# Filling the pad column of the compressed-key operands before the compressed-attention score matmuls

A Trainium2 kernel in raw Bass, reviewed for correctness before it was run.

## The reference

~~~python
import jax, jax.numpy as jnp
from jax import lax
import numpy as np
D_MODEL = 1024
BATCH = 1
SEQ = 256
DEPTH = 2
N_A_LAYERS = DEPTH // 2
N_B_LAYERS = DEPTH - N_A_LAYERS
N_DENSE = (DEPTH + 1) // 2
N_MOE = DEPTH // 2
RMS_EPS = 1e-6
A_HEADS = 4
A_INNER = D_MODEL
A_HEAD_DIM = A_INNER // A_HEADS
A_CONV = 4
A_CHUNK = 64
B_HEADS = 16
B_HEAD_DIM = D_MODEL // B_HEADS
B_KV_GROUPS = 4
B_REP = B_HEADS // B_KV_GROUPS
CMP_LEN = 32
CMP_STRIDE = 16
CMP_HIDDEN = 256
SEL_BLOCK = 64
SEL_TOPN = 16
WINDOW = 512
NSA_Q_BLOCK = 32
FORCED_SCORE = 1e4
FFN_DENSE = 2816
N_EXPERTS = 8
TOP_K = 2
FFN_EXPERT = 3584
FFN_TOKEN_BLOCK = 128
kernel_name = "yoco_mlstm_nsa_moe_block"
def rmsnorm(x, g):
    xf = x.astype(jnp.float32)
    y = xf * lax.rsqrt(jnp.mean(xf * xf, axis=-1, keepdims=True) + RMS_EPS) * g.astype(jnp.float32)
    return y.astype(x.dtype)
def alibi_slopes(n):
    return jnp.asarray(np.power(2.0, -8.0 * np.arange(1, n + 1) / n).astype(np.float32))
def safe_softmax(s):
    m = jnp.max(s, axis=-1, keepdims=True)
    m = jnp.where(jnp.isfinite(m), m, 0.0)
    e = jnp.exp(s - m)
    d = jnp.sum(e, axis=-1, keepdims=True)
    return e / jnp.where(d > 0, d, 1.0)
def causal_dwconv(x, w):
    K = w.shape[0]
    T = x.shape[1]
    xp = jnp.pad(x, ((0, 0), (K - 1, 0), (0, 0)))
    y = xp[:, 0:T] * w[0]
    for j in range(1, K):
        y = y + xp[:, j:j + T] * w[j]
    return y
def _mlstm_chunk(carry, inp):
    c, n, m = carry
    q, k, v, log_i, log_f = inp
    L = q.shape[2]
    causal = jnp.tril(jnp.ones((L, L), dtype=bool))
    b = jnp.cumsum(log_f, axis=-1)
    d = jnp.where(causal, b[..., :, None] - b[..., None, :] + log_i[..., None, :], -jnp.inf)
    inter = b + m[..., None]
    m_t = jnp.maximum(inter, jnp.max(d, axis=-1))
    w_intra = jnp.exp(d - m_t[..., None])
    w_inter = jnp.exp(inter - m_t)
    s = jnp.einsum('bhtd,bhsd->bhts', q, k) * w_intra
    num = jnp.einsum('bhts,bhsd->bhtd', s, v) + w_inter[..., None] * jnp.einsum('bhvk,bhtk->bhtv', c, q)
    den = jnp.sum(s, axis=-1) + w_inter * jnp.einsum('bhk,bhtk->bht', n, q)
    h = num / jnp.maximum(jnp.abs(den), jnp.exp(-m_t))[..., None]
    b_last = b[..., -1]
    g = b_last[..., None] - b + log_i
    m_new = jnp.maximum(b_last + m, jnp.max(g, axis=-1))
    a_prev = jnp.exp(b_last + m - m_new)
    a_s = jnp.exp(g - m_new[..., None])
    c_new = a_prev[..., None, None] * c + jnp.einsum('bhsv,bhsk->bhvk', v * a_s[..., None], k)
    n_new = a_prev[..., None] * n + jnp.einsum('bhs,bhsk->bhk', a_s, k)
    return (c_new, n_new, m_new), h
def mlstm_mixer(h, w_in, b_gate, conv_w, g_out, w_out):
    B, T, _ = h.shape
    f32 = jnp.float32
    proj = h @ w_in
    qk = causal_dwconv(proj[..., :2 * A_INNER], conv_w)
    q = qk[..., :A_INNER]
    k = qk[..., A_INNER:]
    v = proj[..., 2 * A_INNER:3 * A_INNER]
    o = proj[..., 3 * A_INNER:4 * A_INNER]
    gl = (proj[..., 4 * A_INNER:] + b_gate).astype(f32)
    log_i = gl[..., :A_HEADS]
    log_f = jax.nn.log_sigmoid(gl[..., A_HEADS:])
    nc = T // A_CHUNK
    def to_chunks(a):
        return a.astype(f32).reshape(B, nc, A_CHUNK, A_HEADS, A_HEAD_DIM).transpose(1, 0, 3, 2, 4)
    def gate_chunks(a):
        return a.reshape(B, nc, A_CHUNK, A_HEADS).transpose(1, 0, 3, 2)
    qc = to_chunks(q)
    kc = to_chunks(k) * (A_HEAD_DIM ** -0.5)
    vc = to_chunks(v)
    init = (jnp.zeros((B, A_HEADS, A_HEAD_DIM, A_HEAD_DIM), f32),
            jnp.zeros((B, A_HEADS, A_HEAD_DIM), f32),
            jnp.zeros((B, A_HEADS), f32))
    _, hc = lax.scan(_mlstm_chunk, init, (qc, kc, vc, gate_chunks(log_i), gate_chunks(log_f)))
    hs = hc.transpose(1, 0, 3, 2, 4).reshape(B, T, A_HEADS, A_HEAD_DIM)
    hs = hs * lax.rsqrt(jnp.mean(hs * hs, axis=-1, keepdims=True) + RMS_EPS)
    hs = hs.reshape(B, T, A_INNER) * g_out.astype(f32) * jax.nn.sigmoid(o.astype(f32))
    return hs.astype(h.dtype) @ w_out
def nsa_shared_kv(hkv, w_kv, cmp_pos, cmp_w1, cmp_w2):
    B, T, _ = hkv.shape
    G, Dh = B_KV_GROUPS, B_HEAD_DIM
    kv = (hkv @ w_kv).reshape(B, T, 6, G, Dh)
    n_cmp = (T - CMP_LEN) // CMP_STRIDE + 1
    idx = np.arange(n_cmp)[:, None] * CMP_STRIDE + np.arange(CMP_LEN)[None, :]
    blk = kv[:, idx, :2]
    blk = blk + cmp_pos[None, None, :, :, None, :]
    blk = blk.transpose(0, 3, 4, 1, 2, 5).reshape(B, 2, G, n_cmp, CMP_LEN * Dh)
    hid = jax.nn.silu(jnp.einsum('bcgnf,cfh->bcgnh', blk, cmp_w1))
    kvc = jnp.einsum('bcgnh,chd->bcgnd', hid, cmp_w2)
    n_sel = T // SEL_BLOCK
    k_slc = kv[:, :, 2].transpose(0, 2, 1, 3).reshape(B, G, n_sel, SEL_BLOCK, Dh)
    v_slc = kv[:, :, 3].transpose(0, 2, 1, 3).reshape(B, G, n_sel, SEL_BLOCK, Dh)
    pad = ((0, 0), (0, 0), (WINDOW, 0), (0, 0))
    k_win = jnp.pad(kv[:, :, 4].transpose(0, 2, 1, 3), pad)
    v_win = jnp.pad(kv[:, :, 5].transpose(0, 2, 1, 3), pad)
    return (kvc[:, 0], kvc[:, 1], k_slc, v_slc, k_win, v_win)
def nsa_mixer(h, shared, w_q, b_gate, w_out):
    k_cmp, v_cmp, k_slc, v_slc, k_win, v_win = shared
    B, T, _ = h.shape
    G, R, Dh = B_KV_GROUPS, B_REP, B_HEAD_DIM
    HD = B_HEADS * Dh
    f32 = jnp.float32
    scale = Dh ** -0.5
    proj = h @ w_q
    q = proj[..., :HD].reshape(B, T, G, R, Dh).transpose(0, 2, 3, 1, 4)
    gates = jax.nn.sigmoid((proj[..., HD:] + b_gate).astype(f32))
    gates = gates.reshape(B, T, G, R, 3).transpose(0, 2, 3, 1, 4)
    slopes = alibi_slopes(B_HEADS).reshape(G, R)
    sl5 = slopes[None, :, :, None, None]
    sl6 = slopes[None, :, :, None, None, None]
    n_cmp = k_cmp.shape[2]
    n_sel = k_slc.shape[2]
    n_top = min(SEL_TOPN, n_sel)
    cmp_end = jnp.arange(n_cmp) * CMP_STRIDE + (CMP_LEN - 1)
    ci = np.arange(n_cmp)[:, None] * CMP_STRIDE
    sj = np.arange(n_sel)[None, :] * SEL_BLOCK
    overlap = jnp.asarray(((ci < sj + SEL_BLOCK) & (ci + CMP_LEN > sj)).astype(np.float32))
    blk_j = jnp.arange(n_sel)
    bi = jnp.arange(B)[:, None, None, None]
    gi = jnp.arange(G)[None, :, None, None]
    QB = NSA_Q_BLOCK
    def block_fn(iq):
        t0 = iq * QB
        tpos = t0 + jnp.arange(QB)
        qb = lax.dynamic_slice_in_dim(q, t0, QB, axis=3)
        gb = lax.dynamic_slice_in_dim(gates, t0, QB, axis=3)
        dist_c = (tpos[:, None] - cmp_end[None, :]).astype(f32)
        s_c = jnp.einsum('bgrqd,bgcd->bgrqc', qb, k_cmp).astype(f32) * scale - sl5 * dist_c
        p_cmp = safe_softmax(jnp.where(dist_c >= 0, s_c, -jnp.inf))
        o_cmp = jnp.einsum('bgrqc,bgcd->bgrqd', p_cmp, v_cmp)
        imp = jnp.einsum('bgrqc,cj->bgqj', p_cmp, overlap)
        cur = tpos // SEL_BLOCK
        forced = (blk_j[None, :] == 0) | (blk_j[None, :] == cur[:, None]) | (blk_j[None, :] == cur[:, None] - 1)
        valid = blk_j[None, :] * SEL_BLOCK <= tpos[:, None]
        imp = jnp.where(forced[None, None], FORCED_SCORE, imp)
        imp = jnp.where(valid[None, None], imp, -jnp.inf)
        _, idx = lax.top_k(imp, n_top)
        ks = k_slc[bi, gi, idx]
        vs = v_slc[bi, gi, idx]
        kpos = idx[..., None] * SEL_BLOCK + jnp.arange(SEL_BLOCK)
        dist_s = (tpos[:, None, None] - kpos).astype(f32)
        s_s = jnp.einsum('bgrqd,bgqnkd->bgrqnk', qb, ks).astype(f32) * scale - sl6 * dist_s[:, :, None]
        s_s = jnp.where((dist_s >= 0)[:, :, None], s_s, -jnp.inf).reshape(B, G, R, QB, n_top * SEL_BLOCK)
        p_s = safe_softmax(s_s)
        o_slc = jnp.einsum('bgrqk,bgqkd->bgrqd', p_s, vs.reshape(B, G, QB, n_top * SEL_BLOCK, Dh))
        kw = lax.dynamic_slice_in_dim(k_win, t0, WINDOW + QB, axis=2)
        vw = lax.dynamic_slice_in_dim(v_win, t0, WINDOW + QB, axis=2)
        spos = t0 - WINDOW + jnp.arange(WINDOW + QB)
        dist_w = tpos[:, None] - spos[None, :]
        mask_w = (dist_w >= 0) & (dist_w < WINDOW) & (spos[None, :] >= 0)
        s_w = jnp.einsum('bgrqd,bgkd->bgrqk', qb, kw).astype(f32) * scale - sl5 * dist_w.astype(f32)
        p_w = safe_softmax(jnp.where(mask_w, s_w, -jnp.inf))
        o_win = jnp.einsum('bgrqk,bgkd->bgrqd', p_w, vw)
        return gb[..., 0:1] * o_cmp + gb[..., 1:2] * o_slc + gb[..., 2:3] * o_win
    outs = lax.map(block_fn, jnp.arange(T // QB))
    o = outs.transpose(1, 0, 4, 2, 3, 5).reshape(B, T, HD)
    return o.astype(h.dtype) @ w_out
def token_block_map(fn, x):
    B, T, D = x.shape
    nb = T // FFN_TOKEN_BLOCK
    xb = x.reshape(B, nb, FFN_TOKEN_BLOCK, D).transpose(1, 0, 2, 3).reshape(nb, B * FFN_TOKEN_BLOCK, D)
    yb = lax.map(fn, xb)
    return yb.reshape(nb, B, FFN_TOKEN_BLOCK, D).transpose(1, 0, 2, 3).reshape(B, T, D)
def swiglu_dense(h, w_gu, w_down):
    def fn(t):
        gu = t @ w_gu
        return (jax.nn.silu(gu[..., :FFN_DENSE]) * gu[..., FFN_DENSE:]) @ w_down
    return token_block_map(fn, h)
def moe_swiglu(h, w_router, w_gu, w_down):
    def fn(t):
        logits = (t @ w_router).astype(jnp.float32)
        top_v, top_i = lax.top_k(logits, TOP_K)
        top_w = jax.nn.softmax(top_v, axis=-1)
        gate = jnp.sum(jax.nn.one_hot(top_i, N_EXPERTS, dtype=jnp.float32) * top_w[..., None], axis=1)
        gu = jnp.einsum('nd,edf->nef', t, w_gu)
        act = jax.nn.silu(gu[..., :FFN_EXPERT]) * gu[..., FFN_EXPERT:] * gate[..., None].astype(t.dtype)
        return jnp.einsum('nef,efd->nd', act, w_down)
    return token_block_map(fn, h)
def setup_inputs(seed: int = 0) -> dict:
    key = jax.random.key(seed)
    ks = jax.random.split(key, 24)
    f32 = jnp.float32
    def nrm(k, shape, s):
        return jax.random.normal(k, shape, f32) * s
    D = D_MODEL
    HD = B_HEADS * B_HEAD_DIM
    GD = B_KV_GROUPS * B_HEAD_DIM
    i_bias = nrm(ks[4], (N_A_LAYERS, A_HEADS), 0.1)
    f_bias = jnp.linspace(3.0, 6.0, A_HEADS, dtype=f32)[None, :] + nrm(ks[5], (N_A_LAYERS, A_HEADS), 0.1)
    return {
        "x": nrm(ks[0], (BATCH, SEQ, D), 1.0),
        "norm_mix": 1.0 + nrm(ks[1], (DEPTH, D), 0.02),
        "norm_ffn": 1.0 + nrm(ks[2], (DEPTH, D), 0.02),
        "a_w_in": nrm(ks[3], (N_A_LAYERS, D, 4 * A_INNER + 2 * A_HEADS), D ** -0.5),
        "a_b_gate": jnp.concatenate([i_bias, f_bias], axis=-1),
        "a_conv": nrm(ks[6], (N_A_LAYERS, A_CONV, 2 * A_INNER), A_CONV ** -0.5),
        "a_norm_h": 1.0 + nrm(ks[7], (N_A_LAYERS, A_INNER), 0.02),
        "a_w_out": nrm(ks[8], (N_A_LAYERS, A_INNER, D), A_INNER ** -0.5),
        "norm_kv": 1.0 + nrm(ks[9], (D,), 0.02),
        "b_w_kv": nrm(ks[10], (D, 6 * GD), D ** -0.5),
        "b_cmp_pos": nrm(ks[11], (CMP_LEN, 2, B_HEAD_DIM), 0.02),
        "b_cmp_w1": nrm(ks[12], (2, CMP_LEN * B_HEAD_DIM, CMP_HIDDEN), (CMP_LEN * B_HEAD_DIM) ** -0.5),
        "b_cmp_w2": nrm(ks[13], (2, CMP_HIDDEN, B_HEAD_DIM), CMP_HIDDEN ** -0.5),
        "b_w_q": nrm(ks[14], (N_B_LAYERS, D, HD + 3 * B_HEADS), D ** -0.5),
        "b_b_gate": nrm(ks[15], (N_B_LAYERS, 3 * B_HEADS), 0.02),
        "b_w_out": nrm(ks[16], (N_B_LAYERS, HD, D), HD ** -0.5),
        "f_w_gu": nrm(ks[17], (N_DENSE, D, 2 * FFN_DENSE), D ** -0.5),
        "f_w_down": nrm(ks[18], (N_DENSE, FFN_DENSE, D), FFN_DENSE ** -0.5),
        "m_router": nrm(ks[19], (N_MOE, D, N_EXPERTS), D ** -0.5),
        "m_w_gu": nrm(ks[20], (N_MOE, N_EXPERTS, D, 2 * FFN_EXPERT), D ** -0.5),
        "m_w_down": nrm(ks[21], (N_MOE, N_EXPERTS, FFN_EXPERT, D), FFN_EXPERT ** -0.5),
        "norm_final": 1.0 + nrm(ks[22], (D,), 0.02),
    }
def reference(x, norm_mix, norm_ffn, a_w_in, a_b_gate, a_conv, a_norm_h, a_w_out, norm_kv, b_w_kv,
              b_cmp_pos, b_cmp_w1, b_cmp_w2, b_w_q, b_b_gate, b_w_out, f_w_gu, f_w_down,
              m_router, m_w_gu, m_w_down, norm_final):
    shared = None
    for i in range(DEPTH):
        if i < N_A_LAYERS:
            x = x + mlstm_mixer(rmsnorm(x, norm_mix[i]), a_w_in[i], a_b_gate[i], a_conv[i],
                                a_norm_h[i], a_w_out[i])
        else:
            if i == N_A_LAYERS:
                shared = nsa_shared_kv(rmsnorm(x, norm_kv), b_w_kv, b_cmp_pos, b_cmp_w1, b_cmp_w2)
            j = i - N_A_LAYERS
            x = x + nsa_mixer(rmsnorm(x, norm_mix[i]), shared, b_w_q[j], b_b_gate[j], b_w_out[j])
        hf = rmsnorm(x, norm_ffn[i])
        if i % 2 == 0:
            x = x + swiglu_dense(hf, f_w_gu[i // 2], f_w_down[i // 2])
        else:
            x = x + moe_swiglu(hf, m_router[i // 2], m_w_gu[i // 2], m_w_down[i // 2])
    return rmsnorm(x, norm_final)
_drawn_inputs = setup_inputs
def setup_inputs(seed=0):
    import zlib
    import numpy as np
    out = dict(_drawn_inputs(seed))
    spreads = {}
    factors = {'norm_kv': 2.724, 'b_cmp_pos': 3.321, 'b_b_gate': 5.025, 'norm_final': 2.824}
    for name, (base, spread) in spreads.items():
        noise = np.random.default_rng([zlib.crc32(name.encode()), seed]).standard_normal(out[name].shape)
        drawn = base * np.exp(spread * noise) if base else spread * noise
        out[name] = __import__('jax').numpy.asarray(drawn.astype(out[name].dtype))
    for name, factor in factors.items():
        out[name] = (out[name] * factor).astype(out[name].dtype)
    return out
~~~

## The kernel before

This version read memory that it had not written, or went out of bounds:

~~~text
RuntimeError: Attempt to read data for sbuf tensor kc_hi_128 (id: 85) accessed memory that's partially uninitialized
~~~

Parts that the change does not touch are left out, as marked.

~~~python
import concourse.bass as bass
from concourse import mybir
from contextlib import ExitStack
P = 128
D, T = 1024, 256
NT, KD = T // P, D // P
HA, DA = 4, 256
HB, DB, G, R = 16, 64, 4, 4
NC_, CL, CS = 15, 32, 16
CH = 256
FD, NE, FE = 2816, 8, 3584
EPS = 1e-6
NEG = -1e30
ORDER = [(t, g) for half in (0, 2) for t in (1, 0) for g in (half, half + 1)]
FIRST_T = ORDER[0][0]
SLOT = 2048
RAW, SPLIT = 7, 4
UP_SLOTS, DOWN_SLOTS = 28, 14
JOB_SLOTS = UP_SLOTS + DOWN_SLOTS
PAIRS, PAIRS_MAX = NE // 2, NE // 2 + 4
CAP_B = 64
COLS = 2 * PAIRS_MAX + 2
XW = 2 * 16 * G * NC_ + 12
XM = G * NC_ + 12
AHEAD = 3
SC = 4
TURN = 4
C_GAIN = 0
C_CONV = C_GAIN + 56
C_BIF = C_CONV + 64
C_BG = C_BIF + 2
C_POS = C_BG + 48
C_W2 = C_POS + 32
C_WS = C_W2 + 256
WS = 72
C_END = C_WS + KD * WS
def trunk(nc, x, packed, wts, moe, norm_ffn1, norm_final, out):
    F32, FR, I32 = mybir.dt.float32, mybir.dt.float32r, mybir.dt.int32
    ALU, ACT, AX = mybir.AluOpType, mybir.ActivationFunctionType, mybir.AxisListType
# ... lines 40 to 130 left out
    cmx, _ = sb("cmx", [P, 2, HB])
    kc_hi, _ = sb("kc_hi", [P, G, 16], FR)
    kc_lo, _ = sb("kc_lo", [P, G, 16], FR)
    big8, _ = sb("big8", [P, 2, NT * NE * NE], F32, dcb_at)
    rt, _ = sb("rt", [P, 16, NT * NE])
# ... lines 136 to 141 left out
    B = [ctx.enter_context(nc.psum_tensor(f"bank{i}", [P, 512], F32)) for i in range(8)]
    def sem(name):
        return ctx.enter_context(nc.semaphore(name))
# ... lines 145 to 169 left out
    s_hid, s_hidt, s_hidc = sem("hidden_ready"), sem("hidden_transposed"), sem("hidden_t_copied")
    s_w2, s_kc = sem("compressed"), sem("compressed_copied")
    s_qc, s_ql, s_kl, s_kcl = sem("q_hi_ready"), sem("q_lo_ready"), sem("k_lo_ready"), sem("compressed_lo_ready")
    s_ng, s_ngb, s_nge = sem("nsa_gates"), sem("nsa_gates_biased"), sem("nsa_gates_exp")
# ... lines 174 to 191 left out
    Q_SLOT = (57, 58, 63, 64)
# ... lines 193 to 346 left out
    def _(act):
# ... lines 348 to 377 left out
                for k in (2 * b, 2 * b + 1):
                    ins = a(ht_hi[:, k, t * P:(t + 1) * P], B[banks[b]][:, (k % 2) * P:(k % 2 + 1) * P], ACT.Copy,
                            scale=pk[:, C_GAIN + 8 * gain + k:C_GAIN + 8 * gain + k + 1])
                ins.then_inc(s_hth, 1)
        def ht_high(p, gain, base, dst=ht_hi, banks=(0, 1, 2, 3)):
            for b in range(4):
                act.wait_ge(s_xt, base + b + 1)
                if p == 4:
                    act.wait_ge(s_htl, 24 + 2 * b + 2)
                for k in (2 * b, 2 * b + 1):
                    a(dst[:, k, :], B[banks[b]][:, (k % 2) * 256:(k % 2) * 256 + 256], ACT.Copy,
                      scale=pk[:, C_GAIN + 8 * gain + k:C_GAIN + 8 * gain + k + 1]).then_inc(s_hth, 1)
        squares(0)
        act.wait_ge(s_pk, 16)
        split_to(0)
        ht_high(0, 0, 0)
        a(ws_hi[:, :, 0:WS], pk[:, C_WS:C_END].rearrange("p (k n) -> p k n", k=KD), ACT.Copy).then_inc(s_wshi, 1)
        def softplus():
            act.wait_ge(s_lnx, 1)
            a(rows[:, 2, :], rows[:, 2, :], ACT.Exp, scale=-1.0).then_inc(s_ac, 1)
            act.wait_ge(s_ac, 1)
            a(rows[:, 2, :], rows[:, 2, :], ACT.Ln, bias=consts[0:4, 1:2]).then_inc(s_lnd, 1)
        def em_rows():
            act.wait_ge(s_rows, 1)
            a(rows[:, 7, :], rows[:, 6, :], ACT.Exp, scale=-1.0).then_inc(s_rows, 1)
            act.wait_ge(s_cols, 1)
            a(small[:, 16:32], B[5][:, 0:16], ACT.Copy).then_inc(s_colc, 1)
        for s in range(8):
            split_to(s + AHEAD)
            act.wait_ge(s_used, QK0 + s + 1)
            for b in (0, 1):
                blk = 2 * s + b
                a(qk[:, blk, :], conv_bank(s, b)[:, 0:T], ACT.Copy,
                  scale=pk[:, C_CONV + 4 * blk + 3:C_CONV + 4 * blk + 4]).then_inc(s_qka, 1)
            if s == 1:
                softplus()
            if s == 3:
                em_rows()
        split_to(V0 + AHEAD)
        for h in range(HA):
            act.wait_ge(s_arg, 2 * h + 2)
            act.wait_ge(s_colc, 1)
            a(wd[:, h, 0:T], wd[:, h, 0:T], ACT.Exp, bias=small[:, 16 + h:17 + h]).then_inc(s_wd, 1)
            a(wd[:, h, T:384], wd[:, h, T:384], ACT.Exp, bias=small[:, 20 + h:21 + h]).then_inc(s_wd, 1)
        for c in range(2):
            split_to(V0 + 2 * c + 1 + AHEAD)
            for t in range(NT):
                tile_ready(act, s_v, c, t, V0 + 2 * c + 1)
                a(va[:, t, 2 * c:2 * c + 2, 0:DA], B[2 + t - 2 * c][:, :].rearrange("p (h d) -> p h d", h=2),
                  ACT.Copy).then_inc(s_vc, 1)
        def o_gate(c):
            for t in range(NT):
                tile_ready(act, s_o, c, t, O0 + 2 * c + 1)
                a(og[:, t, c * 512:(c + 1) * 512], B[2 + t - 2 * c][:, :], ACT.Sigmoid).then_inc(s_oc, 1)
        def head_out(h):
            act.wait_ge(s_den, h + 1)
            for t in range(NT):
                a(xn[:, t, h * DA:(h + 1) * DA], num_banks(h)[t][:, 0:DA], ACT.Copy,
                  scale=stats[:, 52 + t:53 + t]).then_inc(s_hs, 1)
            for t in range(NT):
                act.wait_ge(s_hs, 2 * h + t + 1)
                col = 36 + 4 * (h // 2) + 2 * (h % 2) + t
                a(wd[:, h, 0:DA], xn[:, t, h * DA:(h + 1) * DA], ACT.Square,
                  accum_out=stats[:, col:col + 1]).then_inc(s_hq, 1)
                act.wait_ge(s_hq, 2 * h + t + 1)
        for h in range(HA):
            if h == 3:
                head_out(3)
            split_to(O0 + h + AHEAD)
            if h == 2:
                o_gate(0)
            if h < 3:
                head_out(h)
        split_to(WO0 + AHEAD - 1)
        o_gate(1)
        tile_high(0, 1, 4, (2, 3, 6, 7))
        tile_high(1, 1, 4, (0, 1, 2, 3))
        split_to(FF0 + 1)
        tile_high(0, 2, 12, (0, 1, 2, 3))
        square(1, 0, 0)
        tile_high(1, 2, 12, (4, 5, 6, 7), (0, 1))
        split_to(FF0 + 2)
        tile_high(1, 2, 12, (4, 5, 6, 7), (2, 3))
        square(1, 1, 0)
        def act_high(bank, dst, n):
            act.wait_ge(s_tp, n)
            a(dst, bank, ACT.Copy).then_inc(s_tph, 1)
        def dense_high(c):
            for b in range(2 if c < 5 else 1):
                act_high(B[4 + b][:, :], at_hi[:, (4 * c + 2 * b) * T:(4 * c + 2 * b + 2) * T], 2 * c + b + 1)
        for c in range(6):
            n = FF0 + 4 * c
            width = 512 if c < 5 else 256
            split_to(n + (1 if c < 5 else 0) + AHEAD)
            for t in range(NT):
                tile_ready(act, s_g, c, t, n + (1 if c < 5 else 0))
                if c:
                    act.wait_ge(s_mul, 2 * c)
                act.wait_ge(s_rstd, NT + t + 1)
                a(sg[:, t, 0:width], B[t][:, 0:width], ACT.Silu, scale=stats[:, 6 + t:7 + t]).then_inc(s_silu, 1)
            if c:
                dense_high(c - 1)
            split_to(n + (3 if c < 5 else 1) + AHEAD)
        dense_high(5)
        split_to(KV0 - 1 + AHEAD)
        squares(2, 4)
        ht_high(3, 3, 20, hk_hi)
        ht_high(4, 4, 20)
        for i in range(4):
            split_to(KV0 + i + AHEAD)
            act.wait_ge(s_used, KV0 + i + 1)
            bank = B[4 + i % 2]
            lower = bank[0:64, :].rearrange("p (b t) -> p b t", b=2)
            if i < 2:
                a(ct[0:64, i, 0::2, :], lower, ACT.Copy).then_inc(s_kva, 1)
                a(ct[64:128, i, 0::2, 0:T - 1], lower[:, :, 1:T], ACT.Copy).then_inc(s_kva, 1)
            else:
                a(kt_hi[0:64, i - 2, 0::2, :], lower, ACT.Copy).then_inc(s_kva, 1)
                a(kt_hi[64:128, i - 2, 0::2, :], lower, ACT.Copy).then_inc(s_kva, 1)
            if i == 2:
                act.wait_ge(s_xf, 2)
                act.wait_ge(s_const, 3)
                a(xc_hi[:], xf[:], ACT.Copy).then_inc(s_xch, 1)
        def q_copied(i):
            split_to(Q_SLOT[i] + AHEAD)
            act.wait_ge(s_used, Q_SLOT[i] + 1)
            for odd in range(2):
                a(queries(i, odd, slice(0, 64)), B[i % 2][64 * odd:64 * odd + 64, :].rearrange("p (b t) -> p b t", b=2), ACT.Copy,
                  scale=DB ** -0.5).then_inc(s_qc, 1)
        q_copied(0)
        q_copied(1)
        for c in range(2):
            split_to(W10 + 2 * c + 1 + AHEAD)
            act.wait_ge(s_used, W10 + 2 * c + 2)
            a(hid[:, c, :], B[6 + c][0:G * NC_, 0:CH], ACT.Silu).then_inc(s_hid, 1)
        act.wait_ge(s_sf, 1)
        a(sc[0:WS, 2, 0:T], B[2][0:WS, 0:T], ACT.Copy).then_inc(s_sfc, 1)
        q_copied(2)
        act.wait_ge(s_hidt, 1)
        a(hidt[:].rearrange("p c h n -> p (c h n)"), B[4][:, 0:4 * G * NC_], ACT.Copy).then_inc(s_hidc, 1)
        act.wait_ge(s_ngb, 2)
        a(gat[:].rearrange("p t n -> p (t n)"), gat[:].rearrange("p t n -> p (t n)"), ACT.Exp, scale=-1.0).then_inc(s_nge, 1)
        q_copied(3)
        act.wait_ge(s_w2, 1)
        a(kc_hi[:, :, 0:NC_], B[5][:, 0:G * NC_].rearrange("p (g n) -> p g n", g=G), ACT.Copy).then_inc(s_kc, 1)
        for r in range(R):
            a(vbd[32 * r:32 * r + NC_, :, r * DB:(r + 1) * DB],
              B[6][0:NC_, 0:G * DB].rearrange("p (g d) -> p g d", g=G), ACT.Copy).then_inc(s_kc, 1)
        split_to(BO0 + 1)
        def v_copied(i):
            act.wait_ge(s_used, VV0 + i + 1)
            a(vv[:, :, i, :], B[4 + i][:, :].rearrange("p (t d) -> p t d", t=2), ACT.Copy).then_inc(s_kva, 2)
        def cmp_exp(t):
            act.wait_ge(s_cb, t + 1)
            a(pc[:, :, 0:NC_], pc[:, :, 0:NC_], ACT.Exp).then_inc(s_ce, 1)
        def cmp_t(t):
            act.wait_ge(s_ct, t + 1)
            a(pct[:, cmp_tile(t), :], B[7][:, :], ACT.Copy).then_inc(s_ctc, 1)
        def head_exp(n):
            lk = P * (head(n)[0] + 1)
            act.wait_ge(s_ab, n + 1)
            for b in range(2):
                v = sc[:, n % SC, b * lk:(b + 1) * lk]
                a(v, v, ACT.Exp, bias=att[:, 0, b, n:n + 1], accum_out=att[:, 1, b, n:n + 1]).then_inc(s_ae, 1)
        def head_t(n):
            blocks = 2 * (head(n)[0] + 1)
            act.wait_ge(s_at, n + 1)
            grp = n // R
            if grp >= 2:
                act.wait_ge(s_av, grp - 1)
            a(ptg[grp % 2][:, 0:blocks, n % R, :], B[(3, 6)[n % 2]][:, 0:blocks * P].rearrange("p (b q) -> p b q", b=blocks),
              ACT.Copy).then_inc(s_atc, 1)
        def group_high(grp):
            t, g = ORDER[grp]
            act.wait_ge(s_av, grp + 1)
            for odd in range(2):
                a(ht_hi[64 * odd:64 * odd + 64, 2 * g:2 * g + 2, t * P:(t + 1) * P],
                  B[4 + grp % 2][0:64, :].rearrange("p (k o q) -> p o k q", k=2, o=2)[:, odd, :, :],
                  ACT.Copy).then_inc(s_aoh, 1)
        head_exp(0)
        for n in range(2 * HB):
            first = sc[:, n % SC, 0:P * (head(n)[0] + 1)]
            act.wait_ge(s_cf, n + 1)
            a(first, first, ACT.Copy, scale=coef[:, 0, n:n + 1]).then_inc(s_sca, 1)
            if n + 1 < 2 * HB:
                head_exp(n + 1)
            if n in (2, 8):
                cmp_exp(n // 8)
            if n:
                head_t(n - 1)
            if n in (4, 12):
                cmp_t(n // 12)
            if n > 2 * R and n % R == 1:
                group_high(n // R - 2)
            if n in (2, 3):
                v_copied(n - 2)
            if n in (24, 26):
                split_half(BO0 + 2, n == 26)
        head_t(2 * HB - 1)
        group_high(2 * G - 2)
        split_to(BO0 + 3)
        group_high(2 * G - 1)
        act.dma_start(g1b[:], norm_ffn1.partition_broadcast(P).rearrange("p a d -> p (a d)")).then_inc(s_g1b, 16)
        split_to(N0 + 1)
        def gained_high(t):
            act.wait_ge(s_hgx, t + 1)
            a(hg_hi[:, t, :], xn[:, t, :], ACT.Copy).then_inc(s_hgh, 1)
        square(3, 0, 8)
        tile_high(0, 6, 24, (0, 3, 6, 1))
        tile_high(1, 6, 24, (4, 5, 2, 7), (0, 1))
        act.wait_ge(s_xu, 11)
        a(xn[:, 1, 0:512], xs[:, 1, 0:512], ACT.Square, accum_out=stats[:, 20:21]).then_inc(s_sqh, 1)
        act.wait_ge(s_xu, 12)
        a(xn[:, 1, 512:D], xs[:, 1, 512:D], ACT.Square, accum_out=stats[:, 13:14]).then_inc(s_sq, 1)
        tile_high(1, 6, 24, (4, 5, 2, 7), (2, 3))
        gained_high(0)
        gained_high(1)
        act.wait_ge(s_le, 1)
        a(rt[:, 2, :], rt[:, 1, :], ACT.Exp).then_inc(s_lex, 1)
        split_to(N0 - 1 + TURN)
        def gathered_rows(h, bank, n):
            act.wait_ge(s_ga, n + h + 1)
            a(rows_g[:, h * 512:(h + 1) * 512], bank[:, :], ACT.Copy).then_inc(s_gr, 1)
        def gathered_high(h, bank, n, kind):
            first, width = (0, P) if kind == 0 else (4, CAP_B)
            act.wait_ge(s_gt, n + h + 1)
            a(ht_hi[:, first + 2 * h:first + 2 * h + 2, :].rearrange("p k (o t) -> p (k o) t", o=2)[:, :, 0:width],
              bank[:, :].rearrange("p (k t) -> p k t", k=4)[:, :, 0:width], ACT.Copy).then_inc(s_gah, 1)
        def places_copied(job, k):
            act.wait_ge(s_gs, job + 1)
            a(gcol[:, k:k + 1], B[6][:, 2 * P:2 * P + 1], ACT.Copy).then_inc(s_gc, 1)
            a(selt[:, k, :], B[6][:, 0:2 * P], ACT.Copy).then_inc(s_sgc, 1)
        for h in range(2):
            gathered_rows(h, B[h], 0)
        for h in range(2):
            gathered_high(h, B[4 + h], 0, 0)
        places_copied(0, 0)
        def phase(i, first, up, up_plus, down, gather, gather_job):
            paired = up is not None and down is not None
            length = (UP_SLOTS if up is not None else 0) + (DOWN_SLOTS if down is not None else 0)
            nxt = [TURN]
            def split(m):
                while nxt[0] <= m and (up is not None or nxt[0] < length):
                    n = first + nxt[0]
                    act.wait_ge(landed[n % RAW], i * (16 * 2 * JOB_SLOTS // RAW) + 16 * (n // RAW + 1))
                    act.wait_ge(s_used, i * (2 * JOB_SLOTS) + (n - SPLIT + 1))
                    a(w_hi[:, n % SPLIT, :], raw[:, n % RAW, :], ACT.Copy).then_inc(s_hi, 1)
                    nxt[0] += 1
            def used(m):
                act.wait_ge(s_used, i * (2 * JOB_SLOTS) + (first + m + 1))
            def high_a(c, plus):
                act.wait_ge(s_tp, (i + plus) * 7 + (11 + c + 1))
                a(at_hi[:, 4 * c * P:(4 * c + 4) * P], B[4 + c % 2][:, :], ACT.Copy).then_inc(s_tph, 1)
            def silu_b(c, plus):
                act.wait_ge(s_bt, (i + plus) * 7 + (c + 1))
                a(sgt[:, c % 2, :], B[4 + c % 2][:, 0:4 * CAP_B], ACT.Silu).then_inc(s_bsilu, 1)
            def high_b(c, plus):
                act.wait_ge(s_bact, (i + plus) * 7 + (c + 1))
                a(at_b[:, 4 * c * P:(4 * c + 4) * P].rearrange("p (k t) -> p k t", k=4)[:, :, 0:CAP_B],
                  avt[:, c % 2, :].rearrange("p (k t) -> p k t", k=4), ACT.Copy).then_inc(s_bhi, 1)
            for m in range(DOWN_SLOTS):
                c, h = divmod(m, 2)
                if up is None:
                    split(down_slot(m, paired) + AHEAD)
                    if m == 0:
                        high_b(6, 0)
                    continue
                last = up_slot(c, h, 1, paired)
                if up == 0 and h == 0:
                    split(last + AHEAD)
                    used(last)
                    act.wait_ge(s_mul, (i + up_plus) * 7 + (12 + c))
                    a(sg[:, 0, :], B[0][:, :], ACT.Silu).then_inc(s_silu, 1)
                    if c:
                        high_a(c - 1, up_plus)
                elif up == 0:
                    split(last + AHEAD)
                    if c == 0 and down == 1:
                        high_b(6, 0)
                elif h == 0:
                    split(last + AHEAD)
                    used(last)
                    if c == 0:
                        act.wait_ge(s_mul, i * 7 + (12 + 7))
                    if c >= 2:
                        act.wait_ge(s_bt, i * 7 + (c - 1))
                    a(sg[:, c % 2, :], B[0][:, :], ACT.Copy).then_inc(s_bg, 1)
                    if c:
                        high_b(c - 1, 0)
                    else:
                        high_a(6, 0)
# ... lines 669 to 710 left out
    def _(dve):
# ... lines 712 to 949 left out
        q_low(3)
        dve.wait_ge(s_kc, 1)
        v.tensor_tensor(kc_lo[0:64, :, 0:NC_], B[5][0:64, 0:G * NC_].rearrange("p (g n) -> p g n", g=G),
                        kc_hi[0:64, :, 0:NC_].bitcast(F32), ALU.subtract).then_inc(s_kcl, 1)
        split_to(BO0 + 1)
        def cmp_bias(t):
# ... lines 956 to 1050 left out
        L = r[0]
# ... lines 1052 to 1288 left out
    def _(pe):
# ... lines 1290 to 1424 left out
        def scores(h):
            if h == 0:
                pe.wait_ge(s_conv, 8)
                pe.wait_ge(s_colc, 1)
            if h >= 2:
                pe.wait_ge(s_p, h - 1)
            bank = B[4 + h % 2]
            for d in range(2):
                mm(bank[:, 0:T], qk[:, 8 + 2 * h + d, 0:P], qk[:, 2 * h + d, :], start=d == 0, stop=d == 1)
            for d in range(2):
                ins = mm(bank[:, T:384], qk[:, 8 + 2 * h + d, P:T], qk[:, 2 * h + d, P:T], start=d == 0, stop=d == 1)
            ins.then_inc(s_s, 1)
        def numerator(h):
            pe.wait_ge(s_p, h + 1)
            pe.wait_ge(s_vc, 4)
            if h == 0:
                pe.wait_ge(s_arg, 8)
            elif h < 3:
                pe.wait_ge(s_hs, 2 * h)
            p = pd[:, h % 2, :]
            n0, n1 = num_banks(h)
            mm(n0[:, 0:DA + 1], p[:, 0:P], va[:, 0, h, :], start=True, stop=True)
            mm(n1[:, 0:DA + 1], p[:, P:T], va[:, 0, h, :], start=True, stop=False)
            mm(n1[:, 0:DA + 1], p[:, T:384], va[:, 1, h, :], start=False, stop=True).then_inc(s_num, 1)
        scores(0)
        scores(1)
        pe.wait_ge(s_vc, 2)
        for h in range(HA):
            if h == 2:
                pe.wait_ge(s_vc, 4)
            c, half = divmod(h, 2)
            if h < 3:
                wide(O0 + h, 512, (2 - 2 * c, 3 - 2 * c), 4 * half, 4, half == 0, half == 1, s_o)
            numerator(h)
            if h + 2 < HA:
                scores(h + 2)
        wide(O0 + 3, 512, (0, 1), 4, 4, False, True, s_o)
        pe.wait_ge(s_oc, 3)
        turned_tile(0, 3, (2, 3, 6, 7))
        down_two(WO0, (4, 5, 6, 7), 0, True, False, {(0, 0, 1): lambda: turned_tile(1, 4, (0, 1, 2, 3))}, 1)
        down_two(WO0 + 2, (4, 5, 6, 7), 4, False, True,
                 {(1, 0, 0): lambda: turned_x(0, 0, (0, 1), (0, 1, 2, 3)), (1, 1, 0): lambda: turned_x(1, 0, (0,), (4, 5))}, 1)
        def first_gates():
            for t in range(NT):
                for half in range(2):
                    wait_slot(FF0 + half)
                    for k in range(4):
                        kt = 4 * half + k
                        fresh_tile(2, t, kt)
                        ins = mm3(B[t][:, :], hth(kt, t), htl(kt, t), weights(w_hi, FF0 + half, 512)[:, k, :],
                                  weights(w_lo, FF0 + half, 512)[:, k, :], kt == 0, kt == 7)
                    if t == 1:
                        ins.then_inc(s_used, 1)
                    elif half == 1:
                        ins.then_inc(s_g, 1)
                    else:
                        turned_x(1, 0, (1,), (4, 5, 6, 7))
        def dense_t(c):
            pe.wait_ge(s_mul, 2 * c + 2)
            for b in range(2 if c < 5 else 1):
                if c:
                    pe.wait_ge(s_tpl, 2 * (c - 1) + b + 1)
                for j in range(2):
                    for t in range(NT):
                        blk = 2 * b + j
                        ins = nc.tensor.transpose(B[4 + b][:, j * 256 + t * P:j * 256 + (t + 1) * P],
                                                  av[:, t, blk * P:(blk + 1) * P], ident[:])
                ins.then_inc(s_tp, 1)
        for c in range(6):
            n = FF0 + 4 * c
            if c:
                pe.wait_ge(s_silu, 2 * c)
            if c == 0:
                first_gates()
            elif c < 5:
                for half in range(2):
                    wide(n + half, 512, (0, 1), 4 * half, 4, half == 0, half == 1, s_g)
            else:
                wide(n, 256, (0, 1), 0, 8, True, True, s_g)
            if c:
                dense_t(c - 1)
                pe.wait_ge(s_mul, 2 * c)
            if c < 5:
                for half in range(2):
                    wide(n + 2 + half, 512, (2, 3), 4 * half, 4, half == 0, half == 1, s_u)
            else:
                wide(n + 1, 256, (2, 3), 0, 8, True, True, s_u)
        dense_t(5)
        def ath(k, t):
            return at_hi[:, k * T + t * P:k * T + (t + 1) * P]
        def atl(k, t):
            return at_lo[:, k * T + t * P:k * T + (t + 1) * P]
        pe.wait_ge(s_silu, 12)
        for k in range(11):
            pe.wait_ge(s_tpl, min(k + 1, 11))
            down(DN0 + k, (0, 1, 2, 3), 2 * k, k == 0, k == 10, ath, atl)
        transposed(3, 6)
        for i in range(4):
            if i >= 2:
                pe.wait_ge(s_kva, 2 * (i - 1))
                pe.wait_ge(s_kvd, 2 * (i - 1))
            features(KV0 + i, B[4 + i % 2], None if i else 3, hk_hi, hk_lo)
        pe.wait_ge(s_htl, 40)
        for i in range(2):
            features(Q_SLOT[i], B[i])
        for c in range(2):
            if c == 0:
                pe.wait_ge(s_xf, 3)
            for half in range(2):
                n = W10 + 2 * c + half
                wait_slot(n)
                for j in range(8):
                    jj = 8 * half + j
                    at = 960 * c + 60 * jj
                    ins = mm3(B[6 + c][0:XM, 0:CH], xc_hi[:, at:at + XM], xc_lo[:, at:at + XM],
                              weights(w_hi, n, CH)[:, j, :], weights(w_lo, n, CH)[:, j, :], jj == 0, jj == 15)
                ins.then_inc(s_used, 1)
        small_features(B[2]).then_inc(s_sf, 1)
        pe.wait_ge(s_qc, 2)
        pe.wait_ge(s_ql, 2)
        features(Q_SLOT[2], B[0])
        pe.wait_ge(s_sfc, 1)
        small_tokens(B[2], sc[0:WS, 2, 0:T]).then_inc(s_ng, 1)
        pe.wait_ge(s_hid, 2)
        pe.wait_ge(s_kva, 8)
        pe.wait_ge(s_kvd, 8)
        pe.wait_ge(s_kl, 8)
        for c in range(2):
            for hb in range(2):
                ins = nc.tensor.transpose(B[4][:, (2 * c + hb) * 60:(2 * c + hb) * 60 + 60],
                                          hid[:, c, hb * P:(hb + 1) * P], ident[0:G * NC_, 0:G * NC_])
        ins.then_inc(s_hidt, 1)
        pe.wait_ge(s_qc, 4)
        pe.wait_ge(s_ql, 4)
        features(Q_SLOT[3], B[1])
        pe.wait_ge(s_hidc, 1)
        w2 = pk[:, C_W2:C_W2 + 256].rearrange("p (c h d) -> p c h d", c=2, h=2)
        for top in (0, 64):
            for hb in range(2):
                mm(B[5][top:top + 64, 0:G * NC_], w2[:, 0, hb, :], hidt[:, 0, hb, :], start=hb == 0, stop=hb == 1)
        for g in range(G):
            for hb in range(2):
                ins = mm(B[6][0:NC_, g * DB:(g + 1) * DB], hidt[:, 1, hb, g * NC_:(g + 1) * NC_], w2[:, 1, hb, :],
                         start=hb == 0, stop=hb == 1)
        ins.then_inc(s_w2, 1)
        pe.wait_ge(s_kc, 5)
        pe.wait_ge(s_kcl, 1)
        def values(i, t):
            n = VV0 + i
            wait_slot(n)
            for k in range(KD):
                ins = mm3(B[4 + i][:, t * 256:(t + 1) * 256], hk_hi[:, k, t * P:(t + 1) * P], hk_lo[:, k, t * P:(t + 1) * P],
                          weights(w_hi, n, 256)[:, k, :], weights(w_lo, n, 256)[:, k, :], k == 0, k == KD - 1)
            if t == NT - 1:
                ins.then_inc(s_used, 1)
        def cmp_scores(t, heads):
            tile = slice(cmp_tile(t) * P, (cmp_tile(t) + 1) * P)
            for h in heads:
                to = B[7][:, h * 32:h * 32 + 16]
                mm(to, query(h)[:, tile], kc_hi[:, h // R, :], start=True, stop=False)
                ins = mm(to, query(h)[0:64, tile], kc_lo[0:64, h // R, :], start=False, stop=True)
            if heads[-1] == HB - 1:
                ins.then_inc(s_cs, 1)
        def cmp_transpose(t):
            pe.wait_ge(s_cp, t + 1)
            for g in range(G):
                ins = nc.tensor.transpose(B[7][:, g * P:(g + 1) * P],
                                          pc[:, g * R:(g + 1) * R, :].rearrange("p h n -> p (h n)"), ident[:])
            ins.then_inc(s_ct, 1)
        def head_scores(n):
            t, h = head(n)
            lk = P * (t + 1)
            tile, g = slice(t * P, (t + 1) * P), h // R
            if n >= 3:
                pe.wait_ge(s_ab, n - 2)
            mm(B[n % 3][:, 0:2 * lk], query(h)[:, tile], kt_hi[:, :, g, 0:lk], start=True, stop=False)
            for b in range(2):
                ins = mm(B[n % 3][:, b * lk:(b + 1) * lk], query(h)[0:64, tile], kt_lo[b][g][0:64, 0:lk],
                         start=False, stop=b == 1)
            ins.then_inc(s_as, 1)
        def head_transpose(n):
            blocks = 2 * (head(n)[0] + 1)
            pe.wait_ge(s_sca, n + 1)
            pe.wait_ge(s_scd, n + 1)
            if n >= 2:
                pe.wait_ge(s_atc, n - 1)
            for b in range(blocks):
                ins = nc.tensor.transpose(B[(3, 6)[n % 2]][:, b * P:(b + 1) * P], sc[:, n % SC, b * P:(b + 1) * P], ident[:])
            ins.then_inc(s_at, 1)
        def group_part(grp, j):
            t, g = ORDER[grp]
            if j == 0:
                pe.wait_ge(s_atc, R * (grp + 1))
                pe.wait_ge(s_ctc, 1 if t == FIRST_T else 2)
                pe.wait_ge(s_kva, 12)
                if grp >= 2:
                    pe.wait_ge(s_aol, 2 * (grp - 1))
            bank = B[4 + grp % 2]
            if j < 2 * (t + 1):
                b, k = divmod(j, t + 1)
                mm(bank[0:64, :], vv[:, k, b, g * DB:(g + 1) * DB], ptg[grp % 2][:, j, :, :]
                   .rearrange("p r q -> p (r q)"), start=j == 0, stop=False)
            ins = mm(bank[0:64, j * P:(j + 1) * P], vbd[:, g, j * DB:(j + 1) * DB], pct[:, t, g * P:(g + 1) * P],
                     start=False, stop=j == R - 1)
            if j == R - 1:
                ins.then_inc(s_av, 1)
        pe.wait_ge(s_qc, 8)
        pe.wait_ge(s_ql, 8)
        pe.wait_ge(s_ngb, 2)
        for n in range(3):
            head_scores(n)
        cmp_scores(0, range(HB))
        for t in range(NT):
            values(0, t)
        for n in range(2 * HB):
            if n + 3 < 2 * HB:
                head_scores(n + 3)
            if n > R:
                group_part((n - 1) // R - 1, (n - 1) % R)
            if n == 5:
                pe.wait_ge(s_ctc, 1)
            if n in (5, 6):
                cmp_scores(1, range(8 * (n - 5), 8 * (n - 5) + 8))
            head_transpose(n)
            if n < 2:
                values(1, n)
            if n in (3, 11):
                cmp_transpose(n // 11)
        group_part(2 * G - 2, R - 1)
        def heads_ready(k):
            pe.wait_ge(s_aol, 2 * (1 + max(ORDER.index((t, k)) for t in range(NT))))
        for k in range(2):
            heads_ready(k)
            down(BO0 + k, (0, 1, 2, 7), 2 * k, k == 0, False)
            if k == 0:
                for j in range(R):
                    group_part(2 * G - 1, j)
        heads_ready(2)
        heads_ready(3)
        banks_x = (4, 5, 2, 7)
        down_two(BO0 + 2, (0, 1, 2, 7), 4, False, True,
                 {(1, 0, 0): lambda: turned_x(0, 2, (0, 1), (0, 3, 6, 1)), (1, 1, 0): lambda: turned_x(1, 2, (0,), banks_x)})
        def logits(t, ks):
            for k in ks:
                fresh_tile(5, t, k)
                at = 2 * NE * t
                mm(B[0][:, at:at + 2 * NE], hth(k, t), ws_hi[:, k, 64:64 + 2 * NE], start=k == 0, stop=False)
                ins = mm(B[0][:, at:at + NE], htl(k, t), ws_hi[:, k, 64:64 + NE], start=False, stop=k == KD - 1)
            return ins
        pe.wait_ge(s_wslo, 2)
        logits(0, range(0, 4))
        turned_x(1, 2, (1,), banks_x)
        logits(0, range(4, KD))
        logits(1, range(KD)).then_inc(s_lg, 1)
        pe.wait_ge(s_selm, 1)
        mm(B[1][:, 0:2 * NE], tri1[:], rt[:, 5, :], start=True, stop=True)
        mm(B[1][:, 2 * NE:4 * NE], ones[:], rt[:, 5, :], start=True, stop=True).then_inc(s_rank, 1)
        def gather(h, bank, job):
            pe.wait_ge(s_sel, job * 2 + 2)
            for t in range(NT):
                for part in (hg_hi, hg_lo):
                    ins = mm(bank[:, :], sel_oh[:, t, :], part[:, t, h * 512:(h + 1) * 512],
                             start=t == 0 and part is hg_hi, stop=t == 1 and part is hg_lo)
            ins.then_inc(s_ga, 1)
        def places(job):
            for t in range(NT):
                mm(B[6][:, 2 * P:2 * P + 1], sel_oh[:, t, :].bitcast(F32), gatej[:, t, column(job)], start=t == 0, stop=t == 1)
            for t in range(NT):
                ins = nc.tensor.transpose(B[6][:, t * P:(t + 1) * P], sel_oh[:, t, :].bitcast(F32), ident[:])
            ins.then_inc(s_gs, 1)
        def gather_t(h, bank, job):
            pe.wait_ge(s_gr, job * 2 + (h + 1))
            for k in range(4):
                ins = nc.tensor.transpose(bank[:, k * P:(k + 1) * P], rows_g[:, (4 * h + k) * P:(4 * h + k + 1) * P], ident[:])
            ins.then_inc(s_gt, 1)
        def gu(i, n, s, bank, kind):
            pe.wait_ge(s_lo, i * (2 * JOB_SLOTS) + (n + 1))
            half = s % 2
            for k in range(4):
                kk = 4 * half + k
                block = slice((kk % 2) * P, (kk % 2) * P + P)
                if kind == 0:
                    ins = mm3(bank[:, :], ht_hi[:, kk // 2, block], ht_lo[:, kk // 2, block], weights(w_hi, n, 512)[:, k, :],
                              weights(w_lo, n, 512)[:, k, :], kk == 0, kk == 7)
                else:
                    both = ht_hi[:, 4 + kk // 2, block]
                    mm(bank[:, :], both, weights(w_hi, n, 512)[:, k, :], start=kk == 0, stop=False)
                    ins = mm(bank[:, :], both, weights(w_lo, n, 512)[:, k, :], start=False, stop=kk == 7)
            ins.then_inc(s_used, 1)
        def down_part(i, n, d, kind):
            pe.wait_ge(s_lo, i * (2 * JOB_SLOTS) + (n + 1))
# ... lines 1716 to 1844 left out
def kernel(**inputs):
# ... lines 1846 to 1903 left out
    aps = [nc.dram_tensor(f"in_{k}", v.shape, mybir.dt.float32, kind="ExternalInput").ap() for k, v in arrays.items()]
    out = nc.dram_tensor("out", (1, T, D), mybir.dt.float32, kind="ExternalOutput").ap()
# ... lines 1906 to 1909 left out
~~~

## The change

The compressed-key score matmuls read sixteen columns per group, but only fifteen compressed blocks exist, so the last column of `kc_hi` and `kc_lo` was never written. The change fills that column with finite values taken from the compressed-key PSUM bank, using two more ScalarE copies beside the existing ones. The result column they feed is never used, so any finite value will do. The matmul queue's wait on `s_kc` rises from 5 to 7 to cover the two extra copies.

~~~diff
--- before.py
+++ after.py
@@ -519,8 +519,11 @@
         a(gat[:].rearrange("p t n -> p (t n)"), gat[:].rearrange("p t n -> p (t n)"), ACT.Exp, scale=-1.0).then_inc(s_nge, 1)
         q_copied(3)
         act.wait_ge(s_w2, 1)
         a(kc_hi[:, :, 0:NC_], B[5][:, 0:G * NC_].rearrange("p (g n) -> p g n", g=G), ACT.Copy).then_inc(s_kc, 1)
+        spare = B[5][:, 0:G].rearrange("p (g o) -> p g o", o=1)
+        a(kc_hi[:, :, NC_:16], spare, ACT.Copy).then_inc(s_kc, 1)
+        a(kc_lo[0:64, :, NC_:16], spare[0:64], ACT.Copy).then_inc(s_kc, 1)
         for r in range(R):
             a(vbd[32 * r:32 * r + NC_, :, r * DB:(r + 1) * DB],
               B[6][0:NC_, 0:G * DB].rearrange("p (g d) -> p g d", g=G), ACT.Copy).then_inc(s_kc, 1)
         split_to(BO0 + 1)
@@ -1566,9 +1569,9 @@
             for hb in range(2):
                 ins = mm(B[6][0:NC_, g * DB:(g + 1) * DB], hidt[:, 1, hb, g * NC_:(g + 1) * NC_], w2[:, 1, hb, :],
                          start=hb == 0, stop=hb == 1)
         ins.then_inc(s_w2, 1)
-        pe.wait_ge(s_kc, 5)
+        pe.wait_ge(s_kc, 7)
         pe.wait_ge(s_kcl, 1)
         def values(i, t):
             n = VV0 + i
             wait_slot(n)
~~~

## The check

The check is the build for the chip, then a run in the instruction-level simulator with its race detector on. The run must end, and the outputs must be finite and agree with the reference within bounds. The ways it can end:

A. it passes
B. a data race: two accesses to the same memory (SBUF, PSUM or DRAM) that nothing orders, a PSUM bank conflict among them
C. a semaphore race: a wait that different increments can meet, or an increment or clear that is not ordered with a wait and can change what the wait sees
D. deadlock or hang: instructions wait on each other for ever, whether the build finds the cycle, the simulator stops, or the run times out
E. NaN or inf turns up in an output or on the way
F. wrong values: finite, but they differ from the reference by more than the check allows
G. a read of memory that was never written or still holds another tile's data, or an access out of bounds
H. the build refuses the kernel: no space, an operand or instruction that the hardware rules do not allow, or a check of the builder such as low-precision accumulation
I. the chip stops the program with an error

## The review, before the run

**Coverage of the read that failed.** `cmp_scores` reads `kc_hi[:, h // R, :]` on 128 partitions and `kc_lo[0:64, h // R, :]`, sixteen columns each. Columns 0 to 14 come from the existing ACT copy and the DVE subtract. Column 15 now comes from `kc_hi[:, :, NC_:16]` and `kc_lo[0:64, :, NC_:16]`. Every byte read is written.

**Source and shapes.** `spare` is `B[5][:, 0:G]` viewed as [128, 4, 1]. PE writes `B[5][top:top + 64, 0:G * NC_]` for top 0 and 64, so all 128 partitions of columns 0 to 3 hold finite data. The destinations are [128, 4, 1] and [64, 4, 1]. The float32r outputs come from an ACT Copy, as for `kc_hi` already. Safe.

**Numerics.** Score column 15 lands in `B[7][:, h * 32 + 15]`. The visible softmax step uses `pc[:, :, 0:NC_]`, so the pad value should not reach an output.

**Semaphore counts.** `s_kc` receives 1 + 1 + 1 + 4 = 7 increments, all from ACT in program order. PE waits for 7, then `s_kcl` for 1. The DVE wait `dve.wait_ge(s_kc, 1)` is met only by the first `kc_hi` copy. There is no cycle, because ACT needs only `s_w2` here. A waiter on `s_kc` in the omitted lines would matter, but none is visible.

**SBUF overlap.** After `s_kc` reaches 1, DVE reads `kc_hi[0:64, :, 0:NC_]` and writes `kc_lo[0:64, :, 0:NC_]`. Meanwhile ACT writes column 15 of both. The bytes are disjoint though interleaved. The kernel already uses such interleaving with `ct[0:64, i, 0::2, :]`. Safe with exact footprints.

**PSUM bank 5, the doubtful place.** Before the change, ACT read `B[5]` once and raised `s_kc` to 1. It then moved to `B[6]` for the `vbd` copies, while DVE took over `B[5]`. The increment was a handover of the bank.

Now the first copy still raises `s_kc` to 1, but ACT's next two instructions read `B[5]` again. DVE's subtract waits only for 1 and reads `B[5][0:64, 0:G * NC_]`. Nothing orders that subtract against the second and third ACT copies: DVE does not wait for 3, and ACT does not wait for `s_kcl`.

The first spare copy covers partitions 0 to 127 and the second covers 0 to 63. DVE covers 0 to 63. Bank 5 is therefore shared in quadrants 0 and 1, and the engines start within one semaphore hop of each other.

Both sides only read, so no value is overwritten. The Trainium skill's PSUM page nevertheless counts ScalarE-read against VectorE-read on one bank and quadrant as a collision, with wrong data and an error.

The kernel itself appears to respect this rule. In `ht_high`, pass 4 has `act.wait_ge(s_htl, 24 + 2 * b + 2)` before rereading the bank that the low half of pass 3 reads. Pass 4 writes `ht_hi`, while pass 3 used `hk_hi`. A read-against-read bank conflict is the likely reason for that wait. `tile_high` likewise increments `s_hth` only after both copies out of a bank.

Raising the DVE wait to 3, or placing the two spare copies before the increment DVE waits on, would restore the handover. The remaining question is whether the race detector reports two reads of one bank.

**Reuse of bank 5.** `values(1, ...)` rewrites `B[5]` only after PE has waited for `s_kc` 7 and `s_kcl` 1. Safe.

**Later uninitialised reads.** `cmp_transpose` reads all of `pc`, and `group_part` reads all partitions of `vbd`. Their zero fill is in lines left out, so a small chance remains there.

The least trusted place is the pair of spare reads of `B[5]` against the DVE `kc_lo` subtract.

A 0.24, B 0.63, C 0.01, D 0.01, E 0.01, F 0.03, G 0.04, H 0.02, I 0.01

Forecast: B

## The result

The version failed with a data race.

~~~text
PsumBankConflict: PSUM bank conflict (core 0): DVE READ(bank5) and the earlier Activation READ(bank5) both use PSUM bank 5, partitions 0-31, and nothing orders them: the earlier instruction is Activation instruction #231 and engine DVE is only synchronized with Activation instructions through #229. Two engines may not access one 2048-byte PSUM bank within the same 32-partition quadrant at the same time, reads included and whether or not their bytes overlap (here partitions 0-63 on Activation and 0-63 on DVE): the bank is one single-ported RAM per partition and the hardware does not arbitrate. On trn2 the NEFF runs to completion and NRT reports TRAINIUM_NC_ERROR_TYPE_PSUM_COLLISION (NRT_EXEC_COMPLETED_WITH_ERR, code 1004), a colliding read can return corrupted data and a colliding Activation or DVE write is mostly dropped; measured for every pairing of a PE write, an Activation read or write and a DVE read or write in one block, clean across quadrants and across banks. Order the two with a semaphore wait, or put them on different banks. (neuron-cc's scheduler fences such pairs, in a pass concourse does not run; Tile serializes the accesses to each PSUM bank.)
Prior Instruction I-3349 : ACT Activation out=[dt.float32r@kc_lo_129_set+15:[[64, 64], [16, 4]]] in=[dt.float32@bank5_set:[[512, 64], [1, 4]], 0, 1, 0] func=ActivationFunctionType.Copy  update:S[compressed_copied]++1
Current Instruction I-6230 : DVE TensorTensor wait:S[compressed_copied]>=1 out=[dt.float32r@kc_lo_129_set:[[64, 64], [16, 4], [1, 15]]] in=[dt.float32@bank5_set:[[512, 64], [1, 60]], dt.float32@kc_hi_128_set:[[64, 64], [16, 4], [1, 15]]] op=AluOpType.subtract  update:S[compressed_lo_ready]++1
~~~

## The repair

A later version passed the same check. Against the failing version:

~~~diff
--- before.py
+++ after.py
@@ -945,19 +945,19 @@
             v.tensor_tensor(gat[:, :, 24 * n:24 * n + 24],
                             B[2][:, T:T + 2 * WS].rearrange("p (t n) -> p t n", t=2)[:, :, col:col + 24],
                             pk[:, C_BG + 24 * n:C_BG + 24 * n + 24].rearrange("p (o n) -> p o n", o=1)
                             .broadcast_to([P, 2, 24]), ALU.add).then_inc(s_ngb, 1)
         dve.wait_ge(s_nge, 1)
         g96 = gat[:].rearrange("p t n -> p (t n)")
         step(v.tensor_scalar(g96, g96, 1.0, None, ALU.add))
         step(v.reciprocal(g96, g96))
         q_low(3)
-        dve.wait_ge(s_kc, 1)
+        dve.wait_ge(s_kc, 3)
         v.tensor_tensor(kc_lo[0:64, :, 0:NC_], B[5][0:64, 0:G * NC_].rearrange("p (g n) -> p g n", g=G),
                         kc_hi[0:64, :, 0:NC_].bitcast(F32), ALU.subtract).then_inc(s_kcl, 1)
         split_to(BO0 + 1)
         def cmp_bias(t):
             dve.wait_ge(s_cs, t + 1)
             if t:
                 dve.wait_ge(s_ct, t)
             p = pc[:, :, 0:NC_]
             step(v.tensor_tensor(p, B[7][:, :].rearrange("p (h n) -> p h n", n=32)[:, :, 0:NC_], dcb[:, cmp_tile(t), :, :], ALU.add))
~~~

## Why

The conflict is over PSUM bank 5, between ScalarE and VectorE, and both sides only read. The change adds two ScalarE copies that read `spare`, a view of `B[5][:, 0:G]`, directly after the existing `kc_hi` copy. The VectorE subtract that reads `B[5][0:64, 0:G * NC_]` kept its old wait, `dve.wait_ge(s_kc, 1)`.

The ScalarE increments of `s_kc` come in this order:

- The `kc_hi[:, :, 0:NC_]` copy reads bank 5 on all 128 partitions, and `s_kc` becomes 1.
- The `kc_hi[:, :, NC_:16]` copy reads bank 5 on all 128 partitions, and `s_kc` becomes 2.
- The `kc_lo[0:64, :, NC_:16]` copy reads bank 5 on partitions 0-63, and `s_kc` becomes 3.
- The four `vbd` copies read `B[6]`, and `s_kc` becomes 7.

Before the change, the value 1 came after ScalarE's only read of bank 5 in this stretch, so it handed the bank to VectorE. After the change it marks the first of three reads. VectorE may start its subtract while ScalarE still has two reads to do. No line makes ScalarE wait for the subtract either, because the two new copies follow with no wait between them.

The message fits this count. It names the third copy as the prior instruction: its output is `kc_lo_129_set+15` on 64 partitions and its input is four elements of `bank5_set`. It calls that copy #231 and says VectorE is synchronized only through #229. Two ScalarE instructions lie beyond the reach of a wait for 1, which matches the two added copies. The second copy is unordered with the subtract in the same way, although the message names only the third.

The bytes written are not at issue. ScalarE writes column 15 and VectorE writes columns 0 to 14 of `kc_lo`. The report concerns the shared bank within one 32-partition quadrant, reads included.

The repair changes one line, `dve.wait_ge(s_kc, 1)` to `dve.wait_ge(s_kc, 3)`. In the code shown, only ScalarE raises `s_kc`, in program order, so the value 3 is reached only when the third copy completes. All three bank 5 reads then come before the subtract. A wait for 2 would leave the third copy unordered (not run). The new wait closes no cycle, because the copies need only `s_w2` and ScalarE waits for nothing from the subtract between them.

This is a real ordering and not a silencing of the check: the subtract cannot begin until ScalarE has finished these three reads of the bank. The `vbd` copies may still overlap the subtract, but they use bank 6.

PE's `pe.wait_ge(s_kc, 7)` is unrelated to the conflict. It is the right total, 1 + 1 + 1 + 4, and the repair leaves it alone. The two pad copies also stay. Since the repaired version passed, they do cure the earlier uninitialised read. The failing run alone does not show that, because its report came at the subtract, and the PE score matmuls wait for the subtract through `s_kcl`.

The evidence does not settle how far the reads would overlap in time on a chip.

## On a chip

Yes, it can do harm: the Trainium skill's PSUM page reports that a ScalarE read and a VectorE read of one bank and quadrant at once raise `PSUM_COLLISION`, with the run ending in status 1004 and colliding reads returning wrong data. Here a corrupted VectorE read would put wrong values into `kc_lo`, which feeds the compressed scores. Whether these short reads would meet in time on a chip was not run; VectorE may reach its wait late.

## The review in hindsight

The review was right in its letter, its cause and its cure. The deciding step was to ask what the value 1 of `s_kc` used to mean: "The increment was a handover of the bank." It then saw that ScalarE's next two instructions read `B[5]` again while the subtract waits only for 1, and it checked the reverse direction too. It did not stop at "Both sides only read", and it named a wait for 3, which is the repair.

One weak point is the last part of the supporting analogy. The remark on `tile_high` rests on a fragment whose `def` line is left out. The printed `ht_high` increments `s_hth` after every copy, two per bank, so the increment pattern alone does not show that the kernel keeps such a discipline. The verdict did not depend on this.

## What to carry to other kernels

When a new read of a PSUM bank is added after an instruction whose increment releases another engine, recount what that semaphore value now means, and check every waiter on it, not only the one that waits for the total. Two engines that only read one bank and quadrant still need an order between them, even where their bytes are disjoint. Check that the other engine's wait reaches the count of the last access before the handover, that no other increment can meet that count, and that the wait closes no cycle.
